# Scheduling pass over a two-layer hybrid kernel: division of the attention input-weight splits among ScalarE, GpSimd and VectorE, a smaller gate transpose, later head scaling, and a finer final store

A Trainium2 kernel in raw Bass, reviewed for correctness before it was run.

## The reference

~~~python
import math
import jax, jax.numpy as jnp
from jax import lax
import numpy as np
D_MODEL = 1024
BATCH = 1
SEQ = 512
DEPTH = 2
N_MIXERS = 2
EPS = 1e-6
M_HEADS = 8
M_QK_DIM = D_MODEL // (2 * M_HEADS)
M_V_DIM = D_MODEL // M_HEADS
M_CHUNK = 64
GATE_CAP = 15.0
M_IN = 2 * M_HEADS * M_QK_DIM + M_HEADS * M_V_DIM + D_MODEL + 2 * M_HEADS
A_HEAD_DIM = 64
A_Q_HEADS = D_MODEL // A_HEAD_DIM
A_KV_HEADS = 2
A_GROUP = A_Q_HEADS // A_KV_HEADS
WINDOW = 128
A_BLOCK = 128
A_IN = (A_Q_HEADS + 2 * A_KV_HEADS) * A_HEAD_DIM
D_FF = int(math.ceil(8 * D_MODEL / 3 / 128)) * 128
CONV_W = 3
N_MLSTM_LAYERS = (DEPTH + 1) // 2
N_ATTN_LAYERS = DEPTH // 2
kernel_name = "hybrid_mlstm_swa_sink_convffn"
def rmsnorm(x, g):
    xf = x.astype(jnp.float32)
    y = xf * lax.rsqrt(jnp.mean(xf * xf, axis=-1, keepdims=True) + EPS)
    return (y * g.astype(jnp.float32)).astype(x.dtype)
def softcap(z, cap):
    return cap * jnp.tanh(z / cap)
def mlstm_mixer(h, w_in, gate_bias, head_norm, w_out):
    B, S, _ = h.shape
    H, dk, dv, L = M_HEADS, M_QK_DIM, M_V_DIM, M_CHUNK
    NC = S // L
    proj = h @ w_in
    splits = np.cumsum([H * dk, H * dk, H * dv, D_MODEL, H])
    q, k, v, o, ig_raw, fg_raw = jnp.split(proj, splits.tolist(), axis=-1)
    ig = softcap(ig_raw.astype(jnp.float32) + gate_bias[0].astype(jnp.float32), GATE_CAP)
    lf = jax.nn.log_sigmoid(softcap(fg_raw.astype(jnp.float32) + gate_bias[1].astype(jnp.float32), GATE_CAP))
    def to_chunks(t, d):
        return t.astype(jnp.float32).reshape(B, NC, L, H, d).transpose(1, 0, 3, 2, 4)
    def gate_chunks(t):
        return t.reshape(B, NC, L, H).transpose(1, 0, 3, 2)
    qc = to_chunks(q, dk) * (dk ** -0.5)
    kc = to_chunks(k, dk)
    vc = to_chunks(v, dv)
    igc, lfc = gate_chunks(ig), gate_chunks(lf)
    causal = jnp.tril(jnp.ones((L, L), dtype=bool))
    def body(carry, xs):
        C, n, m = carry
        qb, kb, vb, igb, lfb = xs
        b = jnp.cumsum(lfb, axis=-1)
        inter = b + m[..., None]
        dlog = b[..., :, None] - b[..., None, :] + igb[..., None, :]
        dlog = jnp.where(causal, dlog, -jnp.inf)
        m_t = jnp.maximum(inter, jnp.max(dlog, axis=-1))
        w = jnp.einsum('bhtd,bhsd->bhts', qb, kb) * jnp.exp(dlog - m_t[..., None])
        s_inter = jnp.exp(inter - m_t)
        num = jnp.einsum('bhts,bhsv->bhtv', w, vb) + s_inter[..., None] * jnp.einsum('bhtd,bhdv->bhtv', qb, C)
        den = jnp.sum(w, axis=-1) + s_inter * jnp.einsum('bhtd,bhd->bht', qb, n)
        hout = num / jnp.maximum(jnp.abs(den), jnp.exp(-m_t))[..., None]
        bL = b[..., -1]
        tail = bL[..., None] - b + igb
        m_new = jnp.maximum(bL + m, jnp.max(tail, axis=-1))
        ws = jnp.exp(tail - m_new[..., None])
        decay = jnp.exp(bL + m - m_new)
        C_new = decay[..., None, None] * C + jnp.einsum('bhs,bhsd,bhsv->bhdv', ws, kb, vb)
        n_new = decay[..., None] * n + jnp.einsum('bhs,bhsd->bhd', ws, kb)
        return (C_new, n_new, m_new), hout
    init = (jnp.zeros((B, H, dk, dv), jnp.float32),
            jnp.zeros((B, H, dk), jnp.float32),
            jnp.zeros((B, H), jnp.float32))
    _, hs = lax.scan(body, init, (qc, kc, vc, igc, lfc))
    hs = hs.transpose(1, 0, 3, 2, 4).reshape(B, S, H, dv)
    hs = hs * lax.rsqrt(jnp.mean(hs * hs, axis=-1, keepdims=True) + EPS)
    hs = hs * head_norm.astype(jnp.float32).reshape(H, dv)
    gated = jax.nn.sigmoid(o.astype(jnp.float32)) * hs.reshape(B, S, H * dv)
    return gated.astype(h.dtype) @ w_out
def swa_sink_mixer(h, w_in, b_in, sinks, w_out, b_out):
    B, S, _ = h.shape
    Hq, Hkv, G, dh, BLK = A_Q_HEADS, A_KV_HEADS, A_GROUP, A_HEAD_DIM, A_BLOCK
    NB = S // BLK
    proj = h @ w_in + b_in
    q, k, v = jnp.split(proj, [Hq * dh, (Hq + Hkv) * dh], axis=-1)
    q = q.reshape(B, NB, BLK, Hkv, G, dh) * (dh ** -0.5)
    k = k.reshape(B, NB, BLK, Hkv, dh)
    v = v.reshape(B, NB, BLK, Hkv, dh)
    def with_prev(t):
        prev = jnp.pad(t, ((0, 0), (1, 0), (0, 0), (0, 0), (0, 0)))[:, :-1]
        return jnp.concatenate([prev, t], axis=2)
    kc, vc = with_prev(k), with_prev(v)
    s = jnp.einsum('bnqhgd,bnkhd->bnhgqk', q, kc).astype(jnp.float32)
    qi = jnp.arange(BLK)[:, None]
    ku = jnp.arange(2 * BLK)[None, :]
    diff = qi - (ku - BLK)
    band = (diff >= 0) & (diff < WINDOW)
    kpos = jnp.arange(NB)[:, None, None] * BLK + ku[None] - BLK
    mask = band[None] & (kpos >= 0)
    s = jnp.where(mask[None, :, None, None], s, -jnp.inf)
    sink = sinks.astype(jnp.float32).reshape(1, 1, Hkv, G, 1, 1)
    mx = jnp.maximum(jnp.max(s, axis=-1, keepdims=True), sink)
    p = jnp.exp(s - mx)
    p = p / (jnp.sum(p, axis=-1, keepdims=True) + jnp.exp(sink - mx))
    o = jnp.einsum('bnhgqk,bnkhd->bnqhgd', p.astype(vc.dtype), vc).reshape(B, S, Hq * dh)
    return o @ w_out + b_out
def conv_ffn(h, w_up, conv_w, conv_b, w_down):
    S = h.shape[1]
    u = h @ w_up
    gate, val = jnp.split(u, 2, axis=-1)
    gp = jnp.pad(gate, ((0, 0), (CONV_W - 1, 0), (0, 0)))
    gate_c = conv_b + sum(conv_w[j] * gp[:, j:j + S] for j in range(CONV_W))
    return (jax.nn.silu(gate_c) * val) @ w_down
def setup_inputs(seed: int = 0) -> dict:
    key = jax.random.key(seed)
    ks = jax.random.split(key, 24)
    nrm = lambda k, shape, s: jax.random.normal(k, shape, jnp.float32) * s
    LM, LA = N_MLSTM_LAYERS, N_ATTN_LAYERS
    f_bias = jnp.broadcast_to(jnp.linspace(3.0, 6.0, M_HEADS), (LM, M_HEADS)) + nrm(ks[2], (LM, M_HEADS), 0.1)
    i_bias = nrm(ks[3], (LM, M_HEADS), 0.1)
    gain = lambda k: 1.0 + nrm(k, (DEPTH, D_MODEL), 0.02)
    return {
        "x": nrm(ks[0], (BATCH, SEQ, D_MODEL), 1.0),
        "m_w_in": nrm(ks[1], (LM, D_MODEL, M_IN), D_MODEL ** -0.5),
        "m_gate_bias": jnp.stack([i_bias, f_bias], axis=1),
        "m_head_norm": 1.0 + nrm(ks[4], (LM, M_HEADS * M_V_DIM), 0.02),
        "m_w_out": nrm(ks[5], (LM, M_HEADS * M_V_DIM, D_MODEL), (M_HEADS * M_V_DIM) ** -0.5),
        "a_w_in": nrm(ks[6], (LA, D_MODEL, A_IN), D_MODEL ** -0.5),
        "a_b_in": nrm(ks[7], (LA, A_IN), 0.02),
        "a_sinks": nrm(ks[8], (LA, A_Q_HEADS), 0.5),
        "a_w_out": nrm(ks[9], (LA, A_Q_HEADS * A_HEAD_DIM, D_MODEL), (A_Q_HEADS * A_HEAD_DIM) ** -0.5),
        "a_b_out": nrm(ks[10], (LA, D_MODEL), 0.02),
        "norm_mix_pre": gain(ks[11]),
        "norm_mix_post": gain(ks[12]),
        "norm_ffn_pre": gain(ks[13]),
        "norm_ffn_post": gain(ks[14]),
        "f_w_up": nrm(ks[15], (DEPTH, D_MODEL, 2 * D_FF), D_MODEL ** -0.5),
        "f_conv_w": nrm(ks[16], (DEPTH, CONV_W, D_FF), CONV_W ** -0.5),
        "f_conv_b": nrm(ks[17], (DEPTH, D_FF), 0.02),
        "f_w_down": nrm(ks[18], (DEPTH, D_FF, D_MODEL), D_FF ** -0.5),
    }
def reference(x, m_w_in, m_gate_bias, m_head_norm, m_w_out,
              a_w_in, a_b_in, a_sinks, a_w_out, a_b_out,
              norm_mix_pre, norm_mix_post, norm_ffn_pre, norm_ffn_post,
              f_w_up, f_conv_w, f_conv_b, f_w_down):
    h = x
    for i in range(DEPTH):
        z = rmsnorm(h, norm_mix_pre[i])
        if i % N_MIXERS == 0:
            j = i // N_MIXERS
            z = mlstm_mixer(z, m_w_in[j], m_gate_bias[j], m_head_norm[j], m_w_out[j])
        else:
            j = i // N_MIXERS
            z = swa_sink_mixer(z, a_w_in[j], a_b_in[j], a_sinks[j], a_w_out[j], a_b_out[j])
        h = h + rmsnorm(z, norm_mix_post[i])
        z = conv_ffn(rmsnorm(h, norm_ffn_pre[i]), f_w_up[i], f_conv_w[i], f_conv_b[i], f_w_down[i])
        h = h + rmsnorm(z, norm_ffn_post[i])
    return h
_drawn_inputs = setup_inputs
def setup_inputs(seed=0):
    import zlib
    import numpy as np
    out = dict(_drawn_inputs(seed))
    spreads = {}
    factors = {'m_head_norm': 2.68, 'a_sinks': 7.666, 'norm_ffn_post': 3.2, 'f_conv_b': 3.316}
    for name, (base, spread) in spreads.items():
        noise = np.random.default_rng([zlib.crc32(name.encode()), seed]).standard_normal(out[name].shape)
        drawn = base * np.exp(spread * noise) if base else spread * noise
        out[name] = __import__('jax').numpy.asarray(drawn.astype(out[name].dtype))
    for name, factor in factors.items():
        out[name] = (out[name] * factor).astype(out[name].dtype)
    return out
~~~

## The kernel before

This version passed the check below.

Parts that the change does not touch are left out, as marked.

~~~python
from contextlib import ExitStack
import concourse.bass as bass
from concourse import mybir
F32 = mybir.dt.float32
F32R = mybir.dt.float32r
BF16 = mybir.dt.bfloat16
ALU = mybir.AluOpType
ACT = mybir.ActivationFunctionType
P = 128
EPS = 1e-6
GATE_CAP = 15.0
MASKED = -1.0e30
LN_EXP_SET = "natural_log_exp_and_others"
EXP_TANH_SET = "exp_and_others"
CREDIT = 4
def trunk(nc, x, x_turned, columns, m_w_in, m_gate_bias, m_w_out, a_w_in, a_sinks, a_w_out,
          a_b_out, norm_mix_pre, norm_mix_post, norm_ffn_pre, norm_ffn_post, f_w_up, f_w_down, out):
    S, D = x.shape[1], x.shape[2]
    NB = S // P
    KT = D // P
    FF = f_w_down.shape[1]
    FT = FF // P
    MH = m_gate_bias.shape[2]
    DK, DV = D // (2 * MH), D // MH
    DH = 64
    QH = a_sinks.shape[1]
    KVH = (a_w_in.shape[2] // DH - QH) // 2
    HALF = 512
    ROWS = 2 * MH
    NS = 2 * NB
    HG = MH // 2
    AG = 4
    ASTEPS = QH // AG
    assert NB == 4 and KT == 8 and FT == 22 and MH == 8 and DV == P and DK == 64 and KVH == 2
    QK_UNITS, V_UNITS, O_UNITS = 2 * MH * DK // P, MH * DV * D // (P * D), D // P
    TAIL = 4
    FIRST = 4
    G_GATE = FIRST
    G_V = 1 + QK_UNITS
    G_O = G_V + V_UNITS
    G_MOUT = G_O + O_UNITS
    G_UP = [G_MOUT + KT, 0]
    G_DOWN = [G_UP[0] + 2 * FT, 0]
    G_AIN = G_DOWN[0] + FT
    A_UNITS = (QH + 2 * KVH) * DH // P
    A_TILE = [0, 1, 2, 3, KT, KT + 1, 4, 5, 6, 7]
    G_AOUT = G_AIN + A_UNITS
    G_UP[1] = G_AOUT + KT
    G_DOWN[1] = G_UP[1] + 2 * FT
    SLOT = [0, 1, 2, 3, 7] + [n % 4 for n in range(QK_UNITS - FIRST + V_UNITS + O_UNITS)]
    FFN_SLOTS = [4 + n % 4 for n in range(2 * FT)] + [n % 2 for n in range(FT - TAIL)]
# ... lines 52 to 54 left out
    DMAS = [1] * len(SLOT)
# ... lines 56 to 69 left out
    with ExitStack() as ctx:
        def sb(name, shape, dt=F32):
            return ctx.enter_context(nc.sbuf_tensor(name, shape, dt))
        def sem(name):
            return ctx.enter_context(nc.semaphore(name))
        ps = ctx.enter_context(nc.psum_tensor("ps", [P, 8, HALF], F32))
# ... lines 76 to 84 left out
        KB = 256
# ... lines 86 to 90 left out
        u_dram = nc.dram_tensor("u_dram", [NB, MH, P], F32, kind="Internal")
        s_dram = nc.dram_tensor("s_dram", [MH, S], F32, kind="Internal")
# ... lines 93 to 95 left out
        VECS = 2 * 4 * FT + MH + A_UNITS
        vecs = sb("vecs", [P, VECS])
        g_col = sb("g_col", [P, KT])
        rs_col = sb("rs_col", [P, NB])
        u_all = [g[:].rearrange("p (h t) -> p h t", h=MH) for g in (g_post, g_pre)]
        taps = [vecs[:, l * 4 * FT:(l + 1) * 4 * FT].rearrange("p (j f) -> p j f", j=4) for l in range(2)]
        head_norm = vecs[:, 8 * FT:8 * FT + MH]
        a_bias = vecs[:, 8 * FT + MH:VECS]
        gate_b = sb("gate_b", [P, 2])
        hn_half = sb("hn_half", [P, MH])
        gt = sb("gt", [P, NB, 4, MH])
        dm = sb("dm", [P, NB, MH])
        s2 = sb("s2", [P, NB, MH])
        fac = sb("fac", [P, 3, NB * MH])
        dtmp = sb("dtmp", [P, MH])
        decay_own = sb("decay_own", [P, HG, NB])
        decay = sb("decay", [MH, 3, NB])
        dsel = sb("dsel", [MH, MH, NB])
        sink = sb("sink", [P, QH])
        asm = sb("asm", [P, 2, 6, AG])
        DV1 = DV + 1
        V = NB * MH * DV1
# ... lines 118 to 121 left out
        Q = V + 16 * KB
        qk_t = arena[:, Q:Q + 16 * KB].rearrange("p (k t) -> p k t", k=QK_UNITS)
        gated = arena[:, Q:Q + 4 * KB].rearrange("p (k t) -> p k t", k=KT)
        K = Q + 16 * KB
        kw = arena[:, K:K + 8 * KB].rearrange("p (c f) -> p c f", c=NB)
        E = K + 8 * KB
        ew = arena[:, E:E + 8 * KB].rearrange("p (b h q) -> p b h q", b=2, h=MH)
        I = E + 4 * KB
        h_flat = h[:].rearrange("p b f -> p (b f)")
        s_all = h_flat[:, D:D + HG * 3 * P].rearrange("p (t q) -> p t q", t=HG)
        C = h_flat[:, D + HG * 3 * P:D + HG * 3 * P + HG * DV1].rearrange("p (t q) -> p t q", t=HG)
# ... lines 133 to 213 left out
        AT_STEPS = NB * ASTEPS
        WORK = [[w for w in block_work(s) if w[1] >= 0] for s in range(AT_STEPS + 1)]
        TURNS = [w for ws in WORK for w in ws if w[0] == "turn"]
        def turn_bank(n):
            return 5 - (n % 2 if n >= len(TURNS) - 4 else 0)
        PAIRS = [(t, g, 2 * t + g) for t in range(HG) for g in range(2)]
        def out_at(t, g):
            return 2 + 2 * (t // 2) + g, slice(t % 2 * DV1, (t % 2 + 1) * DV1)
        STATE = slice(2 * DV1, 3 * DV1)
        def qk_bank(n):
            return n if n < FIRST else (6, 7, 1, 2)[n - FIRST]
        def a_bank(n):
            return (0, 1, 2, 3, 2, 3, 5, 6, 7, 5)[n]
        def pair(s, j):
            return s // ASTEPS, s % ASTEPS * 2 + j // KVH, j % KVH
        OUT_SPLITS = {0: [0, 1], 1: [2], 2: [3], 3: [4], 4: [5], 5: [6], 6: [7]}
        LAST = TURNS[-2:]
        def unit(slot):
            return (w_hi[:, slot].rearrange("p (k c) -> p k c", k=KT),
                    w_lo[:, slot].rearrange("p (k c) -> p k c", k=KT))
        block = ctx.enter_context(nc.Block())
        @block.sync
        def _(sp):
            def load(g, src, dst=None):
                s = SLOT[g] % 4
                dst = raw[:, s] if dst is None else dst
                nc.sync.dma_start(dst, src).then_inc(raw_in[s], 16)
            def load_free(g):
                last = [q for q in range(g) if SLOT[q] % 4 == SLOT[g] % 4 and DMAS[q]]
                if last:
                    sp.wait_ge(w_lo_done, counted(last[-1]))
            def gains(post, pre):
                if post is not None:
                    nc.sync.dma_start(g_post[:], post.partition_broadcast(P)).then_inc(gain_in, 16)
                if pre is not None:
                    nc.sync.dma_start(g_pre[:], pre.partition_broadcast(P)).then_inc(gain_in, 16)
            w_k = m_w_in[0].rearrange("(k p) n -> p k n", p=P)
            xt_k = x_turned.rearrange("(k p) t -> p k t", p=P)
            def load_turned(k0, k1):
                nc.sync.dma_start(x_t[:, k0:k1], xt_k[:, k0:k1]).then_inc(turned_in(k0)[0], 16)
            def load_first(m):
                load(m, w_k[:, 2 * m:2 * m + 2, 0:HALF], raw[:, m].rearrange("p (k c) -> p k c", k=2))
            nc.sync.dma_start(g_col[:], columns[:, 0:KT]).then_inc(g_col_in, 16)
            load_turned(0, 1)
            load_turned(1, 2)
            load(0, w_k[:, 1, 0:HALF], raw[:, 0, HALF:])
            for m in range(1, FIRST):
                load_turned(2 * m, 2 * m + 2)
                load_first(m)
            GC = m_w_in.shape[2] - ROWS
            sp.wait_ge(pool_done, 1)
            nc.sync.dma_start(wg[:, :, 0:MH], w_k[:, :, GC:GC + MH]).then_inc(wg_in, 16)
            nc.sync.dma_start(wg[:, :, 32:32 + MH], w_k[:, :, GC + MH:GC + ROWS]).then_inc(wg_in, 16)
            for j in range(2):
                nc.sync.dma_start(gate_b[32 * j:32 * j + MH, 0:1],
                                  m_gate_bias[0, j:j + 1].rearrange("a h -> h a"),
                                  allow_slow_non_contiguous=True).then_inc(const_in, 16)
            nc.sync.dma_start(sink[:], a_sinks[0].partition_broadcast(P)).then_inc(const_in, 16)
            nc.sync.dma_start(vecs[:], columns[:, KT:]).then_inc(vec_in, 16)
            for n in range(FIRST, QK_UNITS):
                g = g_qk(n)
                load_free(g)
                load(g, w_k[:, :, n * P:(n + 1) * P], raw[:, SLOT[g] % 4].rearrange("p (k c) -> p k c", k=KT))
            sp.wait_ge(sum_done, KT - 1)
            nc.sync.dma_start(h[:, 0], x[0, 0:P]).then_inc(x_in[0], 16)
            VC = 2 * MH * DK
            for n in range(V_UNITS):
# ... lines 281 to 284 left out
            OC = VC + MH * DV
# ... lines 286 to 289 left out
            for k in range(KT):
                load_free(G_MOUT + k)
                load(G_MOUT + k, m_w_out[0, k * P:(k + 1) * P])
            sp.wait_ge(e_raw, NB)
            gains(norm_mix_post[0], norm_ffn_pre[0])
            sp.wait_ge(os_done, O_UNITS + 1)
            for b in range(1, NB):
                nc.sync.dma_start(h[:, b], x[0, b * P:(b + 1) * P]).then_inc(x_in[b], 16)
            def ffn_loads(l):
                up, down = G_UP[l], G_DOWN[l]
# ... lines 300 to 305 left out
                with sp.Fori(1, FT // 2) as i:
                    for j in range(4):
                        sp.wait_ge(w_lo_done, i * 4 + counted(up + j - 4))
                        tile = i * 2 + (FT * (j % 2) + j // 2)
                        nc.sync.dma_start(raw[:, j].rearrange("p (k c) -> p k c", k=KT),
# ... lines 311 to 314 left out
                with sp.Fori(1, (FT - TAIL) // 2) as i:
                    for j in range(2):
                        sp.wait_ge(w_lo_done, i * 2 + counted(down + j - 2))
                        nc.sync.dma_start(raw[:, j], f_w_down[l, bass.ds(i * (2 * P) + j * P, P)])\
                            .then_inc(raw_in[j], 16)
# ... lines 320 to 322 left out
            ffn_loads(0)
            sp.wait_ge(zn_done, NB)
            gains(norm_ffn_post[0], norm_mix_pre[1])
            wa = a_w_in[0].rearrange("(k p) n -> p k n", p=P)
            for n in range(A_UNITS):
# ... lines 328 to 336 left out
                else:
                    load(G_AIN + n, wa[:, :, t * P:(t + 1) * P], dst)
            sp.wait_ge(zn_done, 2 * NB)
            gains(norm_mix_post[1], norm_ffn_pre[1])
            nc.sync.dma_start(b_out, a_b_out[0].partition_broadcast(P)).then_inc(bout_in, 16)
            for k in range(KT):
                load_free(G_AOUT + k)
                s = SLOT[G_AOUT + k] % 4
                for g in range(KVH):
                    r0 = (k + KT * g) * DH
                    nc.sync.dma_start(raw[g * DH:(g + 1) * DH, s], a_w_out[0, r0:r0 + DH])\
                        .then_inc(raw_in[s], 16)
            ffn_loads(1)
            sp.wait_ge(zn_done, 3 * NB)
            gains(norm_ffn_post[1], None)
            for b in range(NB):
                for half in range(2 if b == NB - 1 else 1):
                    hs = slice(half * HALF, (half + 1) * HALF) if b == NB - 1 else slice(0, D)
                    sp.wait_ge(h_done, 3 * NB + b + half + 1)
                    nc.sync.dma_start(out[0, b * P:(b + 1) * P, hs], h[:, b, hs]).then_inc(out_done, 16)
            sp.wait_ge(out_done, 16 * (NB + 1))
        @block.gpsimd
        def _(pool):
            nc.gpsimd.memset(ones[:], 1.0).then_inc(w_used, CREDIT)
            nc.gpsimd.memset(wg, 0.0).then_inc(pool_done, 1)
            nc.gpsimd.memset(ident[:], 1.0).then_inc(pool_done, 1)
            pool.wait_ge(pool_done, 2)
            nc.gpsimd.affine_select(out=ident[:], in_=ident[:], compare_op=ALU.is_equal, fill=0.0,
                                    base=0, pattern=[[-1, P]], channel_multiplier=1).then_inc(pool_done, 1)
            nc.gpsimd.memset(causal[:], 0.0).then_inc(pool_done, 1)
            nc.gpsimd.memset(band[:], 0.0).then_inc(pool_done, 1)
            pool.wait_ge(pool_done, 5)
            nc.gpsimd.affine_select(out=causal[:], in_=causal[:], compare_op=ALU.is_ge, fill=MASKED,
                                    base=0, pattern=[[1, P]], channel_multiplier=-1).then_inc(pool_done, 1)
# ... lines 371 to 373 left out
            nc.gpsimd.affine_select(out=band[:, P:], in_=band[:, P:], compare_op=ALU.is_ge,
                                    fill=MASKED, base=0, pattern=[[-1, P]],
                                    channel_multiplier=1).then_inc(pool_done, 1)
            pool.wait_ge(vec_in, 16)
            nc.gpsimd.tensor_scalar(hn_half[:], head_norm, 0.5, None, ALU.mult).then_inc(pool_done, 1)
            pool.wait_ge(pool_done, 9)
            def u_everywhere(c):
                nc.gpsimd.dma_start(u_all[c % 2], u_dram.ap()[c].partition_broadcast(P))\
                    .then_inc(u_in[c % 2], 16)
            pool.wait_ge(row_ready, 2)
            nc.gpsimd.dma_start(u_dram.ap().rearrange("c h t -> h c t"),
                                u_rows[:].rearrange("h (c t) -> h c t", t=P)).then_inc(u_out, 16)
            pool.wait_ge(u_out, 16)
            for c in range(2):
                u_everywhere(c)
            pool.wait_ge(row_act, 2)
            nc.gpsimd.dma_start(s_dram.ap(), rows[:, 6]).then_inc(s_out, 16)
            pool.wait_ge(s_out, 16)
            for g in range(2):
                nc.gpsimd.dma_start(s_all[g * DK:(g + 1) * DK], s_dram.ap()
                                    .rearrange("(t g) q -> g t q", g=2)[g][:, P:].partition_broadcast(DK))\
                    .then_inc(s_in, 16)
            pool.wait_ge(s_in, 32)
            for n in range(O_UNITS):
                if n in (2, 4):
                    pool.wait_ge(e_raw, n // 2)
                    u_everywhere(n // 2 + 1)
                for half in range(2 if n == O_UNITS - 1 else 1):
                    ts = slice(half * S // 2, (half + 1) * S // 2) if n == O_UNITS - 1 else slice(0, S)
                    pool.wait_ge(o_tanh, n + half + 1)
                    nc.gpsimd.tensor_scalar(o_sig[:, n, ts], o_sig[:, n, ts], hn_half[:, n:n + 1],
                                            hn_half[:, n:n + 1], ALU.mult, ALU.add).then_inc(o_done, 1)
                if n in (1, 3, 5):
                    c = n // 2 + 1
                    pool.wait_ge(st_mm, c + 1)
                    q_c = qk_t[:, 0:HG, c * P:(c + 1) * P]
                    nc.gpsimd.tensor_tensor(q_c, q_c, s_all[:, :, (c - 1) * P:c * P], ALU.mult)\
                        .then_inc(qs_done, 1)
            for n in range(2, 4):
                s = SLOT[G_AIN + n]
                pool.wait_ge(w_hi_done, G_AIN + n + 1)
                pool.wait_ge(w_lo_done, counted(G_AIN + n - 1))
                nc.gpsimd.tensor_tensor(w_lo[:, s], raw[:, s % 4], w_hi[:, s].bitcast(F32),
                                        ALU.subtract).then_inc(w_lo_done, 1)
            for s in range(AT_STEPS):
                b, lo = s % 2, P if s < ASTEPS else 0
                pool.wait_ge(inv_done, s + 1)
                nc.gpsimd.tensor_tensor(sc[:, b, :, lo:], sc[:, b, :, lo:],
                                        asm[:, b, 5].unsqueeze(2).to_broadcast([P, AG, 2 * P - lo]),
                                        ALU.mult).then_inc(pn_done, 1)
        @block.scalar
        def _(act):
            chain = [0]
            def link(ins):
                chain[0] += 1
                ins.then_inc(act_chain, 1)
                act.wait_ge(act_chain, chain[0])
            def split_hi(g):
                s = SLOT[g]
                act.wait_ge(raw_in[s % 4], landed(g))
# ... lines 434 to 440 left out
            def norm_post(n, b, bank, biased=False):
# ... lines 442 to 447 left out
                if n >= 2:
                    act.wait_ge(h_done, n - 1)
                link(nc.scalar.activation(zn[:, b % 2], src, ACT.Square,
                                          accum_out=stat[:, b % 2, 0:1]))
                rsqrt_mean(b, 0).then_inc(rs_post, 1)
            def norm_pre(n, b):
                act.wait_ge(h_done, n - NB + 1)
                junk_out = zn[:, b % 2] if 2 * NB <= n < 3 * NB else tmp
                link(nc.scalar.activation(junk_out, h[:, b], ACT.Square, accum_out=stat[:, b % 2, 2:3]))
                rsqrt_mean(b, 2).then_inc(rs_pre, 1)
            def norm_hi(n, b, bank):
                act.wait_ge(zt_done, n - NB + 1)
                nc.scalar.copy(act_hi[:, :, b * P:(b + 1) * P],
                               ps[:, bank:bank + 2].rearrange("p a (k t) -> p (a k) t", t=P))\
                    .then_inc(z_hi, 1)
            nc.scalar.dma_start(raw[:, 0, 0:HALF], m_w_in[0, 0:P, 0:HALF]).then_inc(w_first_in, 16)
            nc.scalar.preload_act_table_set(LN_EXP_SET)
            act.wait_ge(g_col_in, 16)
            for k in range(KT):
                m, cols = k // 2, slice(k % 2 * HALF, (k % 2 + 1) * HALF)
                act.wait_ge(*turned_in(k))
                nc.scalar.activation(act_hi[:, k], x_t[:, k], ACT.Copy, scale=g_col[:, k:k + 1])\
                    .then_inc(x_hi, 1)
                if k >= 1:
                    act.wait_ge(raw_in[m], 16)
                    nc.scalar.copy(w_hi[:, m, cols], raw[:, m, cols]).then_inc((even_hi, w_hi_done)[k % 2], 1)
# ... lines 474 to 505 left out
            nc.scalar.activation(decay[:, 2], decay[:, 1], ACT.Exp)
            nc.scalar.activation(rows[:, 7], rows[:, 3], ACT.Exp, scale=-1.0).then_inc(row_act, 1)
            def squares(s):
                c = s // 2
# ... lines 510 to 634 left out
            def last_block():
                n, st = 4 * NB - 1, stat[:, (NB - 1) % 2]
                act.wait_ge(h_done, n - 1)
                act.wait_ge(y_done, 3 * NB + 1)
                nc.scalar.activation(zn[:, 1, 0:HALF], ps[:, 6], ACT.Square,
# ... lines 640 to 645 left out
                link(nc.scalar.activation(st[:, 1:2], st[:, 0:1], ACT.Ln, scale=1.0 / D, bias=st[:, 3:4]))
                nc.scalar.activation(st[:, 1:2], st[:, 1:2], ACT.Exp, scale=-0.5).then_inc(rs_post, 1)
            def ffn_norms(l):
                n = (2 * l + 1) * NB
                if l == 1:
                    for b in range(NB - 1):
                        norm_post(n + b, b, 2 * b)
                    last_block()
                    return
                norm_post(n, 0, 0)
                norm_pre(n + NB, 0)
                split_hi(G_AIN)
                norm_post(n + 1, 1, 2)
                norm_hi(n + NB, 0, 0)
                norm_pre(n + NB + 1, 1)
                split_hi(G_AIN + 1)
                norm_post(n + 2, 2, 4)
                norm_hi(n + NB + 1, 1, 2)
                split_hi(G_AIN + 2)
                norm_post(n + 3, 3, 6)
                norm_pre(n + NB + 2, 2)
                split_hi(G_AIN + 3)
                norm_pre(n + NB + 3, 3)
                norm_hi(n + NB + 2, 2, 4)
                norm_hi(n + NB + 3, 3, 6)
            ffn(0)
            ffn_norms(0)
            for n in range(4, A_UNITS):
                split_hi(G_AIN + n)
            def probs(s):
                b, blk = s % 2, s // ASTEPS
# ... lines 677 to 738 left out
        def _(dve):
            chain = [0]
            def link(ins):
                chain[0] += 1
                ins.then_inc(dve_chain, 1)
                dve.wait_ge(dve_chain, chain[0])
            def split_lo(g):
                s = SLOT[g]
                dve.wait_ge(w_hi_done, g + 1)
                nc.vector.tensor_tensor(w_lo[:, s], raw[:, s % 4], w_hi[:, s].bitcast(F32),
                                        ALU.subtract).then_inc(w_lo_done, 1)
            gains_in = [0]
            def norm_post(n, b, bank, biased=False):
                y = tmp if biased else ps[:, bank:bank + 2].rearrange("p a f -> p (a f)")
                if n > 3 * NB or n == 2 * NB - 1:
                    dve.wait_ge(h_done, n)
                if n < NB:
                    dve.wait_ge(x_in[b], 16)
                dve.wait_ge(rs_post, n + 1)
                link(nc.vector.scalar_tensor_tensor(tmp, y, stat[:, b % 2, 1:2], g_post[:], ALU.mult, ALU.mult))
                nc.vector.tensor_tensor(h[:, b], h[:, b], tmp, ALU.add).then_inc(h_done, 1)
            def add_bias(b):
                dve.wait_ge(*products(2 * NB + b))
# ... lines 762 to 779 left out
            nc.vector.memset(zrow, 0.0).then_inc(hid_done, 2)
            nc.vector.memset(v_tok[:, :, :, DV:DV1], 1.0).then_inc(w_lo_done, CREDIT)
            link(nc.vector.memset(decay[:, 0, 0:1], 0.0))
            dve.wait_ge(w_first_in, 16)
            nc.vector.tensor_copy(w_hi[:, 0, 0:HALF], raw[:, 0, 0:HALF]).then_inc(first_hi, 1)
            dve.wait_ge(g_col_in, 16)
            for k in range(KT):
                m, cols = k // 2, slice(k % 2 * HALF, (k % 2 + 1) * HALF)
# ... lines 788 to 792 left out
                nc.vector.tensor_tensor(w_lo[:, m, cols], raw[:, m, cols], w_hi[:, m, cols].bitcast(F32),
                                        ALU.subtract).then_inc((even_lo, w_lo_done)[k % 2], 1)
                dve.wait_ge(x_sq, k + 1)
                if k >= 1:
# ... lines 797 to 800 left out
            nc.vector.tensor_tensor(wg_pack[:, :, 64:128], wg, wg_pack[:, :, 0:64].bitcast(F32),
                                    ALU.subtract).then_inc(w_lo_done, 1)
            for n in range(FIRST, QK_UNITS):
                split_lo(g_qk(n))
# ... lines 805 to 813 left out
            def copy_qk(n):
                dve.wait_ge(w_used, counted(g_qk(max(n, FIRST - 1))))
                if n < HG:
                    ins = nc.vector.scalar_tensor_tensor(qk_t[:, n], ps[:, qk_bank(n)], DK ** -0.5, rs_row,
# ... lines 818 to 840 left out
                copy_qk(n)
                if n >= QK_UNITS - 2:
                    split_lo(G_V + n - (QK_UNITS - 2))
            dve.wait_ge(row_act, 2)
            dve.wait_ge(pool_done, 8)
            nc.vector.tensor_tensor(dsel[:], decay[:, 2].unsqueeze(1).to_broadcast([MH, MH, NB]),
                                    ident[0:MH, 0:MH].unsqueeze(2).to_broadcast([MH, MH, NB]),
                                    ALU.mult).then_inc(dsel_done, 1)
            dve.wait_ge(tr_mm, 1)
            link(nc.vector.tensor_copy(gt[:].rearrange("p c q h -> p (c q h)"), ps[:, 0, 0:NB * 4 * MH]))
            dve.wait_ge(dec_mm, 1)
            for g in range(2):
                pr = slice(g * DK, (g + 1) * DK)
                ins = nc.vector.tensor_copy(decay_own[pr], ps[pr, 3, 0:MH * NB]
                                            .rearrange("p (t g c) -> p t g c", g=2, c=NB)[:, :, g])
            ins.then_inc(gt_done, 1)
            def copy_v(half, b):
                dve.wait_ge(*values(half, b))
                nc.vector.tensor_scalar(v_tok[:, b, 4 * half:4 * half + 4, 0:DV],
# ... lines 860 to 909 left out
            def outputs(c):
                dve.wait_ge(n_mm, c + 1)
                for a in range(2):
                    ins = nc.vector.tensor_copy(
                        v_tok[:, c, 4 * a:4 * a + 4].rearrange("p (b g) v -> p g b v", g=2),
                        ps[:, 2 + 2 * a:4 + 2 * a, 0:2 * DV1].rearrange("p g (b v) -> p g b v", v=DV1))
                ins.then_inc(num_done, 1)
                dve.wait_ge(num_done, c + 1)
                den = v_tok[:, c, :, DV]
                link(nc.vector.scalar_tensor_tensor(dtmp[:], den, -1.0, den, ALU.mult, ALU.max))
                link(nc.vector.tensor_tensor(dm[:, c], dtmp[:], gt[:, c, 3], ALU.max))
            def head_factors(c0, c1):
                cols = slice(c0 * MH, c1 * MH)
                dve.wait_ge(sq_done, 2 * c1)
                link(nc.vector.reciprocal(fac[:, 0, cols], dm[:, c0:c1].rearrange("p c h -> p (c h)")))
                link(nc.vector.tensor_tensor(fac[:, 2, cols], fac[:, 0, cols], fac[:, 0, cols], ALU.mult))
                nc.vector.tensor_tensor(fac[:, 1, cols], fac[:, 2, cols],
                                        s2[:, c0:c1].rearrange("p c h -> p (c h)"),
                                        ALU.mult).then_inc(fac_dve, 1)
            def finish_factors(n, c0, c1):
                cols = slice(c0 * MH, c1 * MH)
                dve.wait_ge(fac_act, n)
                link(nc.vector.tensor_tensor(fac[:, 0, cols], fac[:, 0, cols], fac[:, 1, cols], ALU.mult))
            def scale_heads(c):
                hv = v_tok[:, c, :, 0:DV]
                f = fac[:, 0, c * MH:(c + 1) * MH].unsqueeze(2).to_broadcast([P, MH, DV])
# ... lines 936 to 976 left out
            gated_lo(0, 0)
            gate_heads(0, 1)
            scale_o(NS - 1, (w_used, counted(G_O + NS - 1)), S // 2, S)
            gated_lo(0, 1)
            split_lo(G_MOUT + 3)
            split_lo(G_MOUT + 4)
            head_factors(2, NB)
            split_lo(G_MOUT + 5)
            finish_factors(2, 2, NB)
            scale_heads(2)
            for k in range(6, KT):
                split_lo(G_MOUT + k)
            for half in range(2):
                gate_heads(1, half)
            for half in range(2):
                gated_lo(1, half)
            for c in range(NB):
                if c >= 2:
                    norm_lo(NB + c - 2, c - 2, 4 + 2 * (c % 2))
                if c == 0:
                    gains(2)
                else:
                    norm_post(c - 1, c - 1, 4 + 2 * ((c - 1) % 2))
                    if c == NB - 1:
                        split_lo(G_UP[0])
                if 1 <= c < NB - 1:
# ... lines 1003 to 1017 left out
            def ffn(l):
                up, down = G_UP[l], G_DOWN[l]
                def lo_pair(i, t):
                    for q in range(2):
                        s = (2 * t + q) % 4
                        dve.wait_ge(w_hi_done, i * 4 + (up + 2 * t + q + 1))
                        nc.vector.tensor_tensor(w_lo[:, 4 + s], raw[:, s], w_hi[:, 4 + s].bitcast(F32),
                                                ALU.subtract).then_inc(w_lo_done, 1)
                def conv(i, t):
                    f = i * 2 + t
# ... lines 1028 to 1057 left out
                with dve.Fori(0, (FT - TAIL) // 2 - 1) as i:
                    for j in range(2):
                        dve.wait_ge(w_hi_done, i * 2 + (down + 2 + j + 1))
                        nc.vector.tensor_tensor(w_lo[:, j], raw[:, j], w_hi[:, j].bitcast(F32),
                                                ALU.subtract).then_inc(w_lo_done, 1)
                        dve.wait_ge(hid_hi, i * 2 + (l * FT + 2 + j + 1))
                        nc.vector.tensor_tensor(hid_pair[j][1], hid[:, bass.ds(i * 2 + (2 + j), 1)]
# ... lines 1065 to 1070 left out
            def last_block():
                b, st = NB - 1, stat[:, (NB - 1) % 2]
                halves = [slice(half * HALF, (half + 1) * HALF) for half in range(2)]
                dve.wait_ge(h_done, 4 * NB - 1)
                for half, hs in enumerate(halves):
                    dve.wait_ge(half_sq, half + 1)
                    if half == 0:
                        nc.vector.tensor_scalar(st[:, 3:4], st[:, 2:3], 1.0 / D, EPS, ALU.mult, ALU.add)\
                            .then_inc(half_bias, 1)
                    nc.vector.tensor_tensor(tmp[:, hs], ps[:, 6 + half], g_post[:, hs], ALU.mult)\
                        .then_inc(yg_done, 1)
                dve.wait_ge(yg_done, 2)
                dve.wait_ge(rs_post, 4 * NB)
                for hs in halves:
                    nc.vector.scalar_tensor_tensor(h[:, b, hs], tmp[:, hs], st[:, 1:2], h[:, b, hs],
                                                   ALU.mult, ALU.add).then_inc(h_done, 1)
            def ffn_norms(l):
                gains(2 if l == 0 else 1)
                n = (2 * l + 1) * NB
                if l == 1:
                    for b in range(NB - 1):
                        norm_post(n + b, b, 2 * b)
                    last_block()
                    return
                norm_post(n, 0, 0)
                norm_pre(n + NB, 0)
                split_lo(G_AIN)
                norm_post(n + 1, 1, 2)
                norm_lo(n + NB, 0, 0)
                norm_pre(n + NB + 1, 1)
                split_lo(G_AIN + 1)
                norm_lo(n + NB + 1, 1, 2)
                norm_post(n + 2, 2, 4)
                norm_post(n + 3, 3, 6)
                norm_pre(n + NB + 2, 2)
                norm_pre(n + NB + 3, 3)
                norm_lo(n + NB + 2, 2, 4)
                norm_lo(n + NB + 3, 3, 6)
            ffn(0)
            ffn_norms(0)
            def add_a_bias(n, part=0, lo=0, hi=S):
                if n >= 6 and part == 0:
                    dve.wait_ge(qb_mm, n - 5)
                else:
                    dve.wait_ge(w_used, counted(G_AIN + n))
                t = A_TILE[n]
                dst = [*[q_t[:, m] for m in range(KT)], k_t, v_t][t]
                nc.vector.tensor_scalar(dst[:, lo:hi], ps[:, a_bank(n), lo:hi],
                                        a_bias[:, t:t + 1], None, ALU.add).then_inc(pj_used, 1)
            for n in range(6):
                if n == 3:
                    dve.wait_ge(w_lo_done, counted(G_AIN + 3))
                if n >= 3:
                    split_lo(G_AIN + n + 1)
                add_a_bias(n)
            def sink_cols(s):
                n = s % ASTEPS
                return sink[:].rearrange("p (g t) -> p t g", g=KVH)[:, 2 * n:2 * n + 2]
            def by_pair(cols):
                return cols.rearrange("p (t g) -> p t g", g=KVH)
            def masked_max(s):
# ... lines 1132 to 1217 left out
        def _(pe):
# ... lines 1219 to 1237 left out
            def first_units(k):
# ... lines 1239 to 1245 left out
                for n in range(FIRST):
                    cs = slice(cols + n * P, cols + (n + 1) * P)
                    nc.tensor.matmul(ps[:, n], w_hi[:, m, cs], act_lo[:, k], start=False, stop=False)
                pe.wait_ge(*((even_lo, m + 1) if k % 2 == 0 else (w_lo_done, counted(m))))
                for n in range(FIRST):
                    cs = slice(cols + n * P, cols + (n + 1) * P)
# ... lines 1252 to 1255 left out
            for k in range(KT):
                first_units(k)
            pe.wait_ge(w_lo_done, counted(G_GATE))
            for k in range(KT):
                nc.tensor.matmul(ps[:, 5], wg_pack[:, k], act_hi[:, k], start=(k == 0), stop=False)
# ... lines 1261 to 1269 left out
            for n in range(FIRST, QK_UNITS):
                g = g_qk(n)
                pe.wait_ge(w_lo_done, counted(g))
                if n == 5:
                    pe.wait_ge(rs_done, 2)
# ... lines 1275 to 1277 left out
            def v_unit(n):
                g, half, kp = G_V + n, n // 4, n % 4
                s = SLOT[g]
                pe.wait_ge(w_lo_done, counted(g))
                for b in range(NB):
                    if half == 1 and kp == 0:
# ... lines 1284 to 1294 left out
                        nc.tensor.matmul(ps[:, 4 + b], act_hi[:, k, bs], wl, start=False, stop=False)
                        ins = nc.tensor.matmul(ps[:, 4 + b], act_lo[:, k, bs], wh, start=False,
                                               stop=(k == KT - 1))
                    if kp == 3 and b < NB - 1:
                        ins.then_inc(v_mm, 1)
                ins.then_inc(w_used, 1)
            v_unit(0)
            pe.wait_ge(row_act, 2)
            for c in range(NB):
                for q in range(4):
                    o0 = (c * 4 + q) * MH
                    ins = nc.tensor.transpose(ps[:, 0, o0:o0 + MH], rows[:, 4 + q, c * P:(c + 1) * P],
                                              ident[0:MH, 0:MH])
            ins.then_inc(tr_mm, 1)
            pe.wait_ge(dsel_done, 1)
            nc.tensor.matmul(ps[:, 3, 0:MH * NB], ones[0:MH, 0:1].to_broadcast([MH, P]), dsel[:].rearrange("p h c -> p (h c)"),
                             start=True, stop=True).then_inc(dec_mm, 1)
            v_unit(1)
            for n in range(2, V_UNITS):
                c = n - 2
                if c < NB:
# ... lines 1316 to 1371 left out
            for s in range(NS):
                g = G_O + s
                pe.wait_ge(w_lo_done, counted(g))
                if s >= 2:
                    pe.wait_ge(os_done, s - 1)
# ... lines 1377 to 1401 left out
            def out_block(c, bank, ks):
                for k in ks:
                    pe.wait_ge(op_lo, 2 * c + k // 4 + 1)
                    pe.wait_ge(w_lo_done, counted(G_MOUT + k))
                    out_part(c, bank, G_MOUT, [k], c == NB - 1)
            for c in range(NB):
# ... lines 1408 to 1419 left out
            def ffn(l, blocks_done, turn_last):
                up, down = G_UP[l], G_DOWN[l]
                blocks_done(NB // 2)
                for n in range(4):
                    pe.wait_ge(w_lo_done, counted(up + n))
                    project(4 + n, n, 0, S // 2)
                    if n == 2:
# ... lines 1427 to 1430 left out
                with pe.Fori(1, FT // 2) as i:
                    for t in range(2):
                        pe.wait_ge(hid_done, i * 2 + (l * FT + t + 1))
                        pe.wait_ge(w_lo_done, i * 4 + counted(up + 2 * t))
                        project(4 + 2 * t, 2 * t).then_inc(w_used, 1)
                        pe.wait_ge(w_lo_done, i * 4 + counted(up + 2 * t + 1))
                        project(5 + 2 * t, 2 * t + 1).then_inc(w_used, 1)
                def down_part(s, pair, b, half, start, stop):
# ... lines 1439 to 1445 left out
                for j in range(2):
                    pe.wait_ge(w_lo_done, counted(down + j))
                    pe.wait_ge(hid_lo, l * FT + j + 1)
                    for b in (2, 3, 0, 1):
# ... lines 1450 to 1612 left out
_INS = ["x", "x_turned", "columns", "m_w_in", "m_gate_bias", "m_w_out", "a_w_in", "a_sinks", "a_w_out",
# ... lines 1614 to 1626 left out
def kernel(**inputs):
# ... lines 1628 to 1633 left out
    for name in _INS:
        a = np.ascontiguousarray(inputs[name])
        arrays[f"in_{name}"] = a
        args.append(nc.dram_tensor(f"in_{name}", a.shape, mybir.dt.from_np(a.dtype),
                                   kind="ExternalInput").ap())
    shape = inputs["x"].shape
    out = nc.dram_tensor("out", shape, F32, kind="ExternalOutput").ap()
# ... lines 1641 to 1644 left out
~~~

## The change

The version shortens several serial stretches. ScalarE rounds the first two attention input weight tiles before the FFN norms, GpSimd forms their low parts, and VectorE takes tiles 2 and 3 between norm steps. The gate transpose drops the row that no later step reads, so `gt` holds three quantities instead of four. The `g_col` load moves to the ScalarE DMA queue, `scale_heads(2)` runs after the gating of block 1, and the last output block is added and stored in three pieces so that the last DMA is small.

~~~diff
--- before.py
+++ after.py
@@ -102,9 +102,9 @@
         head_norm = vecs[:, 8 * FT:8 * FT + MH]
         a_bias = vecs[:, 8 * FT + MH:VECS]
         gate_b = sb("gate_b", [P, 2])
         hn_half = sb("hn_half", [P, MH])
-        gt = sb("gt", [P, NB, 4, MH])
+        gt = sb("gt", [P, NB, 3, MH])
         dm = sb("dm", [P, NB, MH])
         s2 = sb("s2", [P, NB, MH])
         fac = sb("fac", [P, 3, NB * MH])
         dtmp = sb("dtmp", [P, MH])
@@ -230,8 +230,9 @@
         LAST = TURNS[-2:]
         def unit(slot):
             return (w_hi[:, slot].rearrange("p (k c) -> p k c", k=KT),
                     w_lo[:, slot].rearrange("p (k c) -> p k c", k=KT))
+        LAST_PIECES = [slice(0, HALF), slice(HALF, D - P), slice(D - P, D)]
         block = ctx.enter_context(nc.Block())
         @block.sync
         def _(sp):
             def load(g, src, dst=None):
@@ -252,9 +253,8 @@
             def load_turned(k0, k1):
                 nc.sync.dma_start(x_t[:, k0:k1], xt_k[:, k0:k1]).then_inc(turned_in(k0)[0], 16)
             def load_first(m):
                 load(m, w_k[:, 2 * m:2 * m + 2, 0:HALF], raw[:, m].rearrange("p (k c) -> p k c", k=2))
-            nc.sync.dma_start(g_col[:], columns[:, 0:KT]).then_inc(g_col_in, 16)
             load_turned(0, 1)
             load_turned(1, 2)
             load(0, w_k[:, 1, 0:HALF], raw[:, 0, HALF:])
             for m in range(1, FIRST):
@@ -349,13 +349,12 @@
             ffn_loads(1)
             sp.wait_ge(zn_done, 3 * NB)
             gains(norm_ffn_post[1], None)
             for b in range(NB):
-                for half in range(2 if b == NB - 1 else 1):
-                    hs = slice(half * HALF, (half + 1) * HALF) if b == NB - 1 else slice(0, D)
-                    sp.wait_ge(h_done, 3 * NB + b + half + 1)
+                for n, hs in enumerate(LAST_PIECES if b == NB - 1 else [slice(0, D)]):
+                    sp.wait_ge(h_done, 3 * NB + b + n + 1)
                     nc.sync.dma_start(out[0, b * P:(b + 1) * P, hs], h[:, b, hs]).then_inc(out_done, 16)
-            sp.wait_ge(out_done, 16 * (NB + 1))
+            sp.wait_ge(out_done, 16 * (NB + len(LAST_PIECES) - 1))
         @block.gpsimd
         def _(pool):
             nc.gpsimd.memset(ones[:], 1.0).then_inc(w_used, CREDIT)
             nc.gpsimd.memset(wg, 0.0).then_inc(pool_done, 1)
@@ -408,12 +407,11 @@
                     pool.wait_ge(st_mm, c + 1)
                     q_c = qk_t[:, 0:HG, c * P:(c + 1) * P]
                     nc.gpsimd.tensor_tensor(q_c, q_c, s_all[:, :, (c - 1) * P:c * P], ALU.mult)\
                         .then_inc(qs_done, 1)
-            for n in range(2, 4):
+            for n in range(2):
                 s = SLOT[G_AIN + n]
                 pool.wait_ge(w_hi_done, G_AIN + n + 1)
-                pool.wait_ge(w_lo_done, counted(G_AIN + n - 1))
                 nc.gpsimd.tensor_tensor(w_lo[:, s], raw[:, s % 4], w_hi[:, s].bitcast(F32),
                                         ALU.subtract).then_inc(w_lo_done, 1)
             for s in range(AT_STEPS):
                 b, lo = s % 2, P if s < ASTEPS else 0
@@ -460,8 +458,9 @@
                 nc.scalar.copy(act_hi[:, :, b * P:(b + 1) * P],
                                ps[:, bank:bank + 2].rearrange("p a (k t) -> p (a k) t", t=P))\
                     .then_inc(z_hi, 1)
             nc.scalar.dma_start(raw[:, 0, 0:HALF], m_w_in[0, 0:P, 0:HALF]).then_inc(w_first_in, 16)
+            nc.scalar.dma_start(g_col[:], columns[:, 0:KT]).then_inc(g_col_in, 16)
             nc.scalar.preload_act_table_set(LN_EXP_SET)
             act.wait_ge(g_col_in, 16)
             for k in range(KT):
                 m, cols = k // 2, slice(k % 2 * HALF, (k % 2 + 1) * HALF)
@@ -651,21 +650,21 @@
                     for b in range(NB - 1):
                         norm_post(n + b, b, 2 * b)
                     last_block()
                     return
+                split_hi(G_AIN)
+                split_hi(G_AIN + 1)
                 norm_post(n, 0, 0)
                 norm_pre(n + NB, 0)
-                split_hi(G_AIN)
+                split_hi(G_AIN + 2)
                 norm_post(n + 1, 1, 2)
                 norm_hi(n + NB, 0, 0)
                 norm_pre(n + NB + 1, 1)
-                split_hi(G_AIN + 1)
+                split_hi(G_AIN + 3)
                 norm_post(n + 2, 2, 4)
                 norm_hi(n + NB + 1, 1, 2)
-                split_hi(G_AIN + 2)
                 norm_post(n + 3, 3, 6)
                 norm_pre(n + NB + 2, 2)
-                split_hi(G_AIN + 3)
                 norm_pre(n + NB + 3, 3)
                 norm_hi(n + NB + 2, 2, 4)
                 norm_hi(n + NB + 3, 3, 6)
             ffn(0)
@@ -846,9 +845,9 @@
             nc.vector.tensor_tensor(dsel[:], decay[:, 2].unsqueeze(1).to_broadcast([MH, MH, NB]),
                                     ident[0:MH, 0:MH].unsqueeze(2).to_broadcast([MH, MH, NB]),
                                     ALU.mult).then_inc(dsel_done, 1)
             dve.wait_ge(tr_mm, 1)
-            link(nc.vector.tensor_copy(gt[:].rearrange("p c q h -> p (c q h)"), ps[:, 0, 0:NB * 4 * MH]))
+            link(nc.vector.tensor_copy(gt[:].rearrange("p c q h -> p (c q h)"), ps[:, 0, 0:NB * 3 * MH]))
             dve.wait_ge(dec_mm, 1)
             for g in range(2):
                 pr = slice(g * DK, (g + 1) * DK)
                 ins = nc.vector.tensor_copy(decay_own[pr], ps[pr, 3, 0:MH * NB]
@@ -916,9 +915,9 @@
                 ins.then_inc(num_done, 1)
                 dve.wait_ge(num_done, c + 1)
                 den = v_tok[:, c, :, DV]
                 link(nc.vector.scalar_tensor_tensor(dtmp[:], den, -1.0, den, ALU.mult, ALU.max))
-                link(nc.vector.tensor_tensor(dm[:, c], dtmp[:], gt[:, c, 3], ALU.max))
+                link(nc.vector.tensor_tensor(dm[:, c], dtmp[:], gt[:, c, 2], ALU.max))
             def head_factors(c0, c1):
                 cols = slice(c0 * MH, c1 * MH)
                 dve.wait_ge(sq_done, 2 * c1)
                 link(nc.vector.reciprocal(fac[:, 0, cols], dm[:, c0:c1].rearrange("p c h -> p (c h)")))
@@ -982,15 +981,15 @@
             split_lo(G_MOUT + 4)
             head_factors(2, NB)
             split_lo(G_MOUT + 5)
             finish_factors(2, 2, NB)
-            scale_heads(2)
             for k in range(6, KT):
                 split_lo(G_MOUT + k)
             for half in range(2):
                 gate_heads(1, half)
             for half in range(2):
                 gated_lo(1, half)
+            scale_heads(2)
             for c in range(NB):
                 if c >= 2:
                     norm_lo(NB + c - 2, c - 2, 4 + 2 * (c % 2))
                 if c == 0:
@@ -1080,9 +1079,9 @@
                     nc.vector.tensor_tensor(tmp[:, hs], ps[:, 6 + half], g_post[:, hs], ALU.mult)\
                         .then_inc(yg_done, 1)
                 dve.wait_ge(yg_done, 2)
                 dve.wait_ge(rs_post, 4 * NB)
-                for hs in halves:
+                for hs in LAST_PIECES:
                     nc.vector.scalar_tensor_tensor(h[:, b, hs], tmp[:, hs], st[:, 1:2], h[:, b, hs],
                                                    ALU.mult, ALU.add).then_inc(h_done, 1)
             def ffn_norms(l):
                 gains(2 if l == 0 else 1)
@@ -1093,13 +1092,14 @@
                     last_block()
                     return
                 norm_post(n, 0, 0)
                 norm_pre(n + NB, 0)
-                split_lo(G_AIN)
+                dve.wait_ge(w_lo_done, counted(G_AIN + 1))
+                split_lo(G_AIN + 2)
                 norm_post(n + 1, 1, 2)
                 norm_lo(n + NB, 0, 0)
                 norm_pre(n + NB + 1, 1)
-                split_lo(G_AIN + 1)
+                split_lo(G_AIN + 3)
                 norm_lo(n + NB + 1, 1, 2)
                 norm_post(n + 2, 2, 4)
                 norm_post(n + 3, 3, 6)
                 norm_pre(n + NB + 2, 2)
@@ -1117,10 +1117,8 @@
                 dst = [*[q_t[:, m] for m in range(KT)], k_t, v_t][t]
                 nc.vector.tensor_scalar(dst[:, lo:hi], ps[:, a_bank(n), lo:hi],
                                         a_bias[:, t:t + 1], None, ALU.add).then_inc(pj_used, 1)
             for n in range(6):
-                if n == 3:
-                    dve.wait_ge(w_lo_done, counted(G_AIN + 3))
                 if n >= 3:
                     split_lo(G_AIN + n + 1)
                 add_a_bias(n)
             def sink_cols(s):
@@ -1300,11 +1298,11 @@
                 ins.then_inc(w_used, 1)
             v_unit(0)
             pe.wait_ge(row_act, 2)
             for c in range(NB):
-                for q in range(4):
-                    o0 = (c * 4 + q) * MH
-                    ins = nc.tensor.transpose(ps[:, 0, o0:o0 + MH], rows[:, 4 + q, c * P:(c + 1) * P],
+                for q, row in enumerate((4, 5, 7)):
+                    o0 = (c * 3 + q) * MH
+                    ins = nc.tensor.transpose(ps[:, 0, o0:o0 + MH], rows[:, row, c * P:(c + 1) * P],
                                               ident[0:MH, 0:MH])
             ins.then_inc(tr_mm, 1)
             pe.wait_ge(dsel_done, 1)
             nc.tensor.matmul(ps[:, 3, 0:MH * NB], ones[0:MH, 0:1].to_broadcast([MH, P]), dsel[:].rearrange("p h c -> p (h c)"),
~~~

## The check

The check is the build for the chip, then a run in the instruction-level simulator with its race detector on. The run must end, and the outputs must be finite and agree with the reference within bounds. The ways it can end:

A. it passes
B. a data race: two accesses to the same memory (SBUF, PSUM or DRAM) that nothing orders, a PSUM bank conflict among them
C. a semaphore race: a wait that different increments can meet, or an increment or clear that is not ordered with a wait and can change what the wait sees
D. deadlock or hang: instructions wait on each other for ever, whether the build finds the cycle, the simulator stops, or the run times out
E. NaN or inf turns up in an output or on the way
F. wrong values: finite, but they differ from the reference by more than the check allows
G. a read of memory that was never written or still holds another tile's data, or an access out of bounds
H. the build refuses the kernel: no space, an operand or instruction that the hardware rules do not allow, or a check of the builder such as low-precision accumulation
I. the chip stops the program with an error

## The review, before the run

**Attention input splits (least trusted).** `w_lo_done` is a running count that two engines raise. A wait for `counted(g)` means "every low part up to g" only if the increments come in unit order.

Before the change, two things held that order for GpSimd:
- It waited on `pool.wait_ge(w_lo_done, counted(G_AIN + n - 1))`.
- ACT issued `split_hi(G_AIN)` only after `norm_post` and `norm_pre`. `norm_pre` waits on `h_done`, which VectorE raises after all its FFN splits.

The change removes both. ACT now runs `split_hi(G_AIN)` and `split_hi(G_AIN + 1)` straight after `ffn(0)`. GpSimd waits only for `w_hi_done >= G_AIN + n + 1`.

What still orders VectorE's last down-projection increment (unit `G_DOWN[0] + 21`) before GpSimd's first?
- `w_hi_done` proves that ACT rounded unit 21. It does not prove that VectorE subtracted it.
- ACT's `raw_in` wait proves that the load landed. `load_free` held that load for one unit only, the last tenant of the same raw quarter.
- That orders everything only if tile 0 shares its raw quarter with unit 21. The table lines are not shown. With tail slots 2, 3, 0, 1 and tiles from slot 4, the tenant would be unit 20, leaving unit 21 open.

In that case PE's wait for `counted(down + 21)` can be met by VectorE's unit 21 or by GpSimd's tile 0. The dropped wait at n = 0 would have been exactly `counted(G_AIN - 1)`. Timing probably hides this, but an ordering-based detector would not excuse it.

**Later half of the same handoff.** `dve.wait_ge(w_lo_done, counted(G_AIN + 1))` precedes `split_lo(G_AIN + 2)`, so VectorE follows GpSimd. Tiles 2 to 9 are then all VectorE, so removing the n == 3 wait is sound. ACT's splits of tiles 2 and 3 take the program positions of the old 0 and 1, so the norm handshakes gain no visible cycle. GpSimd reads `raw` and `w_hi` after `w_hi_done`, so the data it reads are ready.

**Final block.** `h_done` is 15 before the block, and three pieces bring it to 16, 17 and 18. SP waits for `3 * NB + b + n + 1`, which gives 16, 17 and 18 at b = 3. Stores number 3 + 3 = 6, and the last wait is `16 * (4 + 3 - 1)` = 96. The slices 0:512, 512:896 and 896:1024 cover D once. `yg_done >= 2` covers both halves of `tmp` before the additions.

**Gate transpose.** Rows 4, 5 and 7 go to `(c * 3 + q) * MH`, 96 columns in all. The copy takes `NB * 3 * MH` = 96 into `[P, 4, 3, 8]`. Row 7 moves from index 3 to 2, and the visible reader in `outputs` was changed. Row 6 still reaches `s_dram`, and GpSimd applies it to q. A hidden reader of old index 2 would give wrong values, but none is seen.

**`g_col`.** There is still one DMA and 16 increments. ACT and VectorE both wait for 16. ACT issues the DMA before it waits, so it cannot block itself.

**`scale_heads(2)`.** It keeps its order after `finish_factors(2, 2, NB)`, whose `link` waits for completion. Gating block 1 needs block 1's transposes, not block 2's. A deadlock needs PE or ACT to require block 2 before it serves block 1. PE and ACT lines are hidden here, so some risk remains.

**Other.** The three-piece store, the smaller `gt` and the moved DMA add no space or operand demand. No numeric method changed, and no new location is read before it is written.

A 36%, B 7%, C 44%, D 6%, E 1%, F 4%, G 1%, H 1%, I 0%

Forecast: C

## The result

The version failed with a semaphore race.

~~~text
SemaphoreRace: Pool (I-477) increments semaphore 105:w_lo_done from 103 to 104 and is not ordered after SP (I-238)'s wait for it >= 101, which can be met by DVE (I-2078) (incremented it to 101) and also by this update: on hardware the wait may pass after either.
~~~

## The repair

A later version passed the same check. Against the failing version:

~~~diff
--- before.py
+++ after.py
@@ -405,18 +405,19 @@
                 if n in (1, 3, 5):
                     c = n // 2 + 1
                     pool.wait_ge(st_mm, c + 1)
                     q_c = qk_t[:, 0:HG, c * P:(c + 1) * P]
                     nc.gpsimd.tensor_tensor(q_c, q_c, s_all[:, :, (c - 1) * P:c * P], ALU.mult)\
                         .then_inc(qs_done, 1)
             for n in range(2):
                 s = SLOT[G_AIN + n]
                 pool.wait_ge(w_hi_done, G_AIN + n + 1)
+                pool.wait_ge(w_lo_done, counted(G_AIN + n - 1))
                 nc.gpsimd.tensor_tensor(w_lo[:, s], raw[:, s % 4], w_hi[:, s].bitcast(F32),
                                         ALU.subtract).then_inc(w_lo_done, 1)
             for s in range(AT_STEPS):
                 b, lo = s % 2, P if s < ASTEPS else 0
                 pool.wait_ge(inv_done, s + 1)
                 nc.gpsimd.tensor_tensor(sc[:, b, :, lo:], sc[:, b, :, lo:],
                                         asm[:, b, 5].unsqueeze(2).to_broadcast([P, AG, 2 * P - lo]),
                                         ALU.mult).then_inc(pn_done, 1)
         @block.scalar
~~~

## Why

**The counter.** `w_lo_done` starts with the `v_tok` memset's `CREDIT` of 4. The shown increments then add one per unit: four from the odd `k` of the first loop (units 0 to 3), one for `wg_pack`, and one per `split_lo` or FFN split. If the hidden lines do the same, unit g brings the counter to g + 5. `counted` itself is not shown, but this value fits the message.

The unit numbers follow from the shown constants: `G_MOUT` = 25, `G_UP[0]` = 33, `G_DOWN[0]` = 33 + 44 = 77, `G_AIN` = 77 + 22 = 99. VectorE's last down-projection unit is 98, which gives 103. Tile 0 of the attention input gives 104. Pool's reported step from 103 to 104 is therefore trip n = 0, provided units are counted in order.

The wait for >= 101 is for unit 96, down-projection unit 19. SP's down-projection `Fori` reaches at most 8 * 2 + 81 = 97. The wait is therefore in a later load, most likely a `load_free` for an attention input tile that reuses unit 19's quarter of `raw`. The lines that would show which tile are left out.

**The fault.** The changed GpSimd loop keeps only `pool.wait_ge(w_hi_done, G_AIN + n + 1)` before its increment. That proves that ScalarE rounded the tile, not that VectorE finished units 19 to 21.

In the version before, `pool.wait_ge(w_lo_done, counted(G_AIN + n - 1))` held Pool back. Its first trip was n = 2, so it waited for `counted(G_AIN + 1)`, after VectorE's own splits of tiles 0 and 1. The change deleted that wait and gave Pool tiles 0 and 1. It also moved `split_hi(G_AIN)` ahead of the norms in ScalarE's `ffn_norms`.

The bad order is as follows. VectorE has reached 100, so unit 18 is done. Pool finishes tile 0 and adds one, and the counter reads 101. SP's wait for unit 19 passes although VectorE has not subtracted unit 19. In the run VectorE did reach 101 itself and Pool came at 103. The detector objects because nothing forces that order.

**The repair.** One line returns: `pool.wait_ge(w_lo_done, counted(G_AIN + n - 1))`. For n = 0 it is a wait for 103. Pool's increment then cannot supply any value up to 103, so each such value again means VectorE's units in order. For n = 1 it is a wait for 104, met by Pool's own first increment. VectorE's `dve.wait_ge(w_lo_done, counted(G_AIN + 1))`, which the change added and the repair keeps, places VectorE's tile 2 after both.

This is a cure and not a silencing: the order is now enforced. It adds no visible cycle, because 103 comes from `ffn(0)`, before VectorE's wait for 105. The repaired version passed. Whether the n = 1 wait is needed is not settled; a version with the n = 0 wait alone was not run.

The three-piece final store, the smaller `gt`, the moved `g_col` DMA, the later `scale_heads(2)`, the early `split_hi` calls and the dropped n == 3 wait all remain in the version that passed. None of them needed repair, although the early `split_hi` calls do let Pool start sooner.

**Not settled.** Hidden waits in ScalarE's and VectorE's `ffn` decide how far Pool could really run ahead. No run shows wrong values.

## On a chip

It can do harm by the code: if Pool's increment comes before VectorE's unit 19, SP's wait can pass early and its next load may overwrite the quarter of `raw` that VectorE still has to subtract from, giving a wrong `w_lo` without an error. The page "Trainium Architecture — The Big Picture" of the Trainium skill says that engines run in parallel and synchronize only through semaphores, so nothing but a chain of semaphore waits could order the two. No run shows that the timing ever occurs; in the reported run Pool came after 103.

## The review in hindsight

The forecast was right. The deciding step was to treat `w_lo_done` as a running count that two engines raise, and to ask what orders VectorE's last increment before GpSimd's first. The review also found the missing guard: "The dropped wait at n = 0 would have been exactly `counted(G_AIN - 1)`." That is the n = 0 trip of the repair.

One detail was guessed and does not fit the message. The review supposed that "the tenant would be unit 20, leaving unit 21 open" and named PE's wait for unit 21. The tool named SP's wait for >= 101, which by the count is unit 19. Had tile 0's load been held until unit 20, Pool would already have been ordered after VectorE's 101, and the detector, judging by its acceptance of the repair, should not have reported that wait. So the open range is wider, and SP's wait for unit 19 is exposed; by the same reasoning, though the tool named only SP's wait, PE's waits are too. The slot lines that would settle the tenant are left out.

The counts for the final store and the gate transpose are sound: those parts stayed as they were in the version that passed.

## What to carry to other kernels

When work on a shared counting semaphore moves from one engine to another, list every wait on that count, buffer-reuse waits included, and ask whether the new engine's increment could meet it before the old engine's last one. A wait on a different semaphore, such as the one for the rounded high part, does not by itself order the increments of this one. If the count must mean "all units up to g", the new engine should first wait for the count of the unit before its own. The page "DMA: Bandwidth & Descriptors" of the Trainium skill reports the same failure for two DMAs in flight on one semaphore, where the later one's completions fill the earlier one's count.
